# A change to a kernel

A Trainium2 kernel in Tile. Each change is traced through the code before it is run; then its result is given, and at the end why.

## The inputs

From the reference program:

~~~python
D_MODEL = 2048
BATCH = 1
SEQ = 256
DEPTH = 1
SSM_WIDTH = D_MODEL // 2
SSM_GROUP = 16
SSM_GROUPS = SSM_WIDTH // SSM_GROUP
SSM_STATE = 64
ATTN_WIDTH = D_MODEL - SSM_WIDTH
HEAD_DIM = 128
N_HEADS = ATTN_WIDTH // HEAD_DIM
DILATED_BRANCHES = ((128, 1), (512, 4), (2048, 16))
FFN_HIDDEN = ((8 * D_MODEL + 3 * 256 - 1) // (3 * 256)) * 256
IN_PROJ_WIDTH = SSM_WIDTH + 3 * ATTN_WIDTH
N_MOD = 6
DT_MIN = 1e-3
DT_MAX = 1e-1
NORM_EPS = 1e-6
MASK_VALUE = -1e30
DEPTH_2 = 2
GRID_W = 64
CTX_LEN = 256
ROPE_THETA = 10000.0
Q_BLOCK = 128
LN_EPS = 1e-6
RMS_EPS = 1e-6
A_HEADS = 8
A_Q_LORA = 768
A_KV_LORA = 512
A_NOPE = 128
A_ROPE = 64
A_V = 128
A_SCALE = (A_NOPE + A_ROPE) ** -0.5
B_HEADS = 8
B_KV_HEADS = 2
B_GROUP = B_HEADS // B_KV_HEADS
B_HEAD_DIM = 128
B_SCALE = B_HEAD_DIM ** -0.5
A_WIDTH = A_HEADS * A_V
B_WIDTH = B_HEADS * B_HEAD_DIM
ATTN_WIDTH_2 = A_WIDTH + B_WIDTH
C_EXPAND = 2
C_WIDTH = C_EXPAND * D_MODEL
C_GROUPS = 16
N_EVEN = (DEPTH_2 + 1) // 2
def setup_inputs(seed=0):
    out = dict(first_inputs(seed))
    for name, value in second_inputs(seed + 1).items():
        if name != "x":
            out[name + "_2"] = value
    return out
def setup_inputs(seed=0):
    import zlib
    import numpy as np
    out = dict(_drawn_inputs(seed))
    spreads = {}
    factors = {'norm1_w': 8.0,
     'ssm_a_re': 64.0,
     'ssm_a_im': 64.0,
     'ssm_log_dt': 64.0,
     'ssm_b_re': 64.0,
     'ssm_b_im': 64.0,
     'ssm_c_re': 64.0,
     'ssm_c_im': 64.0,
     'q_norm_w': 8.0,
     'k_norm_w': 8.0,
     'norm2_w': 8.0,
     'ctx_2': 8.0,
     'c_ctx_2': 5.682,
     'ada_b_2': 8.0,
     'ln_b_2': 4.135,
     'w_in_attn_2': 3.416,
     'wq_b_2': 8.0,
     'q_lora_norm_2': 8.0,
     'kv_lora_norm_2': 8.0,
     'wkv_b_2': 5.081,
     'q_norm_b_2': 24.734,
     'k_norm_b_2': 26.119,
     'w_out_attn_2': 3.517}
    for name, (base, spread) in spreads.items():
        noise = np.random.default_rng([zlib.crc32(name.encode()), seed]).standard_normal(out[name].shape)
        drawn = base * np.exp(spread * noise) if base else spread * noise
        out[name] = __import__('jax').numpy.asarray(drawn.astype(out[name].dtype))
    for name, factor in factors.items():
        out[name] = (out[name] * factor).astype(out[name].dtype)
    return out
~~~

## The kernel

This version passes the check below. Parts that the changes do not touch are left out, as marked.

~~~python
from contextlib import ExitStack
import concourse.bass as bass
import concourse.tile as tile
from concourse import mybir
from concourse._compat import with_exitstack
F32 = mybir.dt.float32
F32R = mybir.dt.float32r
I32 = mybir.dt.int32
AF = mybir.ActivationFunctionType
ALU = mybir.AluOpType
AX = mybir.AxisListType
PSUM = bass.MemoryType.PSUM
D = 2048
ND = D // 128
HID = 5632
EPS = 1e-6
ALPHA = 2.0 ** 0.5
# ... lines 18 to 24 stand in the diff
        self.hi_t = []
        self.lo_t = []
    def hi(self, k, t):
        return self.hi_t[k // self.per][:, k % self.per, t * 128:(t + 1) * 128]
    def lo(self, k, t):
        return self.lo_t[k // self.per][:, k % self.per, t * 128:(t + 1) * 128]
class Lane:
    def __init__(self, gen):
        self.gen = gen
        self.debt = 0.0
        self.marks = set()
        self.done = False
        self.hold = None
    def _next(self):
        try:
            r = next(self.gen)
        except StopIteration:
            self.done = True
            return
        if isinstance(r, str):
            self.marks.add(r)
        else:
            self.debt -= r
    def advance(self, amount):
        if self.done:
            return
        self.debt += amount
        while self.debt > 0 and not self.done and self.hold not in self.marks:
            self._next()
        self.debt = min(self.debt, 0.0)
# ... lines 55 to 62 left out
def kernel_body(ctx: ExitStack, tc: tile.TileContext, A, out, stop=None, dump=None):
    nc = tc.nc
    V, S, G, PE, SY = nc.vector, nc.scalar, nc.gpsimd, nc.tensor, nc.sync
    const = ctx.enter_context(tc.tile_pool(name="const", bufs=1))
    wp = ctx.enter_context(tc.tile_pool(name="wp", bufs=1))
    sl = ctx.enter_context(tc.tile_pool(name="sl", bufs=1))
    wk = ctx.enter_context(tc.tile_pool(name="wk", bufs=1))
    pp = ctx.enter_context(tc.tile_pool(name="pp", bufs=1, space=PSUM))
    dp = ctx.enter_context(tc.tile_pool(name="dp", bufs=1, space=bass.MemoryType.DRAM))
    NSLAB = 19 - T["raw"]
    NRAW = T["raw"]
    SIDE = T["side"]
# ... lines 75 to 78 left out
    def slab(shape, dt=F32):
        return sl.tile(shape, dt, name=uname("sl"), tag="sl", bufs=NSLAB)
# ... lines 81 to 87 left out
    def ps_mm():
        return pp.tile([128, 512], F32, name=uname("mm"), tag="mm", bufs=4)
    def ps_tp():
        return pp.tile([128, 512], F32, name=uname("tp"), tag="tp", bufs=2)
    def ps_at():
        return pp.tile([128, 512], F32, name=uname("at"), tag="at", bufs=2)
# ... lines 94 to 97 left out
    def mm(o, l, r, start, stop):
        PE.matmul(o, l, r, start=start, stop=stop)
# ... lines 100 to 110 left out
    S.activation(out=condT[:, 0:16], in_=pc0[:, 0:16], func=AF.Silu)
# ... lines 112 to 119 left out
        V.tensor_scalar(out=w, in0=src, scalar1=float(scale), scalar2=EPS, op0=ALU.mult, op1=ALU.add)
        V.tensor_scalar(out=yi, in0=w.bitcast(I32), scalar1=1, scalar2=None, op0=ALU.logical_shift_right)
        V.tensor_scalar(out=yi, in0=yi, scalar1=-1, scalar2=0x5F3759DF, op0=ALU.mult, op1=ALU.add)
        V.tensor_scalar(out=w, in0=w, scalar1=-0.5, scalar2=None, op0=ALU.mult)
# ... lines 124 to 134 left out
    def split(src, hi, lo):
        S.copy(hi, src)
        V.tensor_sub(lo, src, hi.bitcast(F32))
    def transposes(src, n, nt, evac):
        cpb = 512 // (nt * 128)
        for c0 in range(0, n, cpb):
# ... lines 141 to 152 left out
    def raw_tile(src, n):
        raw = wp.tile([128, 2, 512], F32, name=uname("raw"), tag="raw", bufs=NRAW)
        SY.dma_start(raw[:, :, 0:n], src.rearrange("(k p) n -> p k n", p=128))
        return raw
    def full_tile(src, n):
        tag = "wh" if count[0] % 2 else "wl"
        raw = wp.tile([128, 2, 512], F32, name=uname(tag), tag=tag, bufs=3)
        SY.dma_start(raw[:, :, 0:n], src.rearrange("(k p) n -> p k n", p=128))
        return raw
    def wtile(W, r, cols, n, ns=None):
        raw = wp.tile([128, 2, 512], F32, name=uname("raw"), tag="raw", bufs=NRAW)
        o = 0
        for c, m in cols:
            SY.dma_start(raw[:, :, o:o + m], W[r:r + 256, c:c + m].rearrange("(k p) n -> p k n", p=128))
            o += m
        if ns:
            wh, wl = ns([128, 2, 512], F32R), ns([128, 2, 512], F32R)
        else:
            wh = wp.tile([128, 2, 512], F32R, name=uname("wh"), tag="wh", bufs=3)
            wl = wp.tile([128, 2, 512], F32R, name=uname("wl"), tag="wl", bufs=3)
        split(raw[:, :, 0:n], wh[:, :, 0:n], wl[:, :, 0:n])
        return wh, wl
    def gemm_full(act, W, c0, n, nk):
        ps = [ps_mm() for _ in range(2)]
        for k2 in range(0, nk, 2):
            raw = full_tile(W[k2 * 128:(k2 + 2) * 128, c0:c0 + n], n)
            for kk in range(2):
                k = k2 + kk
                for t in range(2):
                    mm(ps[t][:, 0:n], act[k // 4][:, k % 4, t * 128:(t + 1) * 128], raw[:, kk, 0:n],
                       k == 0, k == nk - 1)
            tick()
        return ps
    def gemm(parts, W, r0, nk, c0, n, korder=None, stagger=0, ns=None, lead=0, between=None):
        ps = [ps_mm() for _ in parts]
        cols = c0 if isinstance(c0, list) else [(c0, n)]
        ks = korder or list(range(nk))
        held = []
        def products(k2, wh, wl, a, t, o):
            for k in (k2, k2 + 1):
                mm(o[:, 0:n], a.hi(k, t), wh[:, k % 2, 0:n], k == ks[0], False)
                mm(o[:, 0:n], a.hi(k, t), wl[:, k % 2, 0:n], False, False)
                mm(o[:, 0:n], a.lo(k, t), wh[:, k % 2, 0:n], False, k == ks[-1])
        for i, k2 in enumerate(ks[0::2]):
            extra = nk // 2 - stagger <= i < nk // 2 - 3 or i < lead - 3
            held.append((k2, *wtile(W, r0 + k2 * 128, cols, n, ns if extra else None)))
            if lead - 1 <= i < nk // 2 - stagger or i == nk // 2 - 1:
                for (a, t), o in zip(parts, ps):
                    for h in held:
                        products(*h, a, t, o)
                    if i == lead - 1 and t == 0:
                        between()
                held = []
            tick()
        return ps
    def ada_acc():
        return wp.tile([128, 1024], F32, name=uname("acc"), tag="acc", bufs=2)
    def ada_add(acc, raw, vec, kk, first=False):
        c = condT[:, vec + kk:vec + kk + 1]
        if first:
            V.tensor_scalar(out=acc, in0=raw, scalar1=c, scalar2=None, op0=ALU.mult)
        else:
            V.scalar_tensor_tensor(out=acc, in0=raw, scalar=c, in1=acc, op0=ALU.mult, op1=ALU.add)
    def ada_col(acc, n):
        b = ps_tp()
        for j in range(n):
            mm(b[:, j:j + 1], acc[:, j * 128:(j + 1) * 128], ones[:, 0:1], True, True)
# ... lines 220 to 228 left out
    def ada_gen(W, bc, col0, vecs, accs, row=False):
# ... lines 230 to 234 left out
        for kk in range(ND):
            raw = wp.tile([128, 2, 512], F32, name=uname("raw"), tag="raw", bufs=NRAW)
            rf = raw.rearrange("p k n -> p (k n)")
# ... lines 238 to 248 left out
    def ada_cols(accs, outs, add, mul=None):
        b = ps_tp()
        for j in range(2 * len(accs)):
            mm(b[32 * j:32 * j + 32], e0, accs[j // 2][:, (j % 2) * 512:(j % 2 + 1) * 512], True, True)
        cols = ada_turn(b, 512, 64 * len(accs))
        for i, (d, c0, bc) in enumerate(outs):
# ... lines 255 to 260 left out
    def ada_row(accs, dst):
        b = ps_tp()
        for j in range(4):
            mm(b[32 * j:32 * j + 32], e0, accs[j // 2][:, (j % 2) * 512:(j % 2 + 1) * 512], True, True)
# ... lines 265 to 268 left out
        for h in range(2):
            dst[h] = slab([128, 1024])
            SY.dma_start(dst[h], d[h:h + 1].rearrange("o j n -> o (j n)").to_broadcast([128, 1024]))
    def ada_quad(b, W, r, c0, n, last):
        m = 1024 // n
        raws = []
        for q in range(0, 4, m):
            raw = wp.tile([128, m, n], F32, name=uname("raw"), tag="raw", bufs=NRAW)
            SY.dma_start(raw, W[(r + q) * 128:(r + q + m) * 128, c0:c0 + n].rearrange("(k p) n -> p k n", p=128))
            raws.append(raw)
            yield 1.0
        for j in range(4):
            mm(b[32 * j:32 * j + 32, 0:n], cz[:, r + j], raws[j // m][:, j % m], r == 0, last)
    def ada_pe(W, i, chunks, dst, add, mul=None):
        for c in chunks:
            b = ps_mm()
            for r in range(0, ND, 4):
                yield from ada_quad(b, W, r, i * D + c * 512, 512, r == ND - 4)
            cols = ada_turn(b, 512, 128)
            o = dst[:, c * 4:c * 4 + 4]
            bc = i * ND + c * 4
# ... lines 290 to 293 left out
    def colt():
        return const.tile([128, ND], F32, name=uname("col"))
# ... lines 296 to 301 left out
    def ada_all():
        def cols(W, bc, i, v, dst, add):
            accs = [ada_acc() for _ in range(2)]
            yield from zipped(*(ada_gen(W, bc, i * D + h * 1024, [v], [accs[h]]) for h in range(2)))
            ada_cols(accs, [(dst, 8 * h, bc + i * ND + 8 * h) for h in range(2)], add)
# ... lines 307 to 311 left out
        def half(W, i, dst, add, mul):
            acc = ada_acc()
            yield from ada_gen(W, 0, i * D, [C_C], [acc])
            ada_cols([acc], [(dst, 0, i * ND)], add, mul)
        def cols1(i, dst, add, mul):
            return zipped(half(w_ada, i, dst, add, mul), ada_pe(w_ada, i, (2, 3), dst, add, mul))
# ... lines 318 to 324 left out
        for dsts, i, add in (((shl, shc), 0, 0.0), ((scl, scc), 1, 1.0)):
            for h in range(2):
                accs = [ada_acc() for _ in range(2)]
                yield from ada_gen(aw[0], 96, i * D + h * 1024, [C_C2, C_CC], accs)
                ada_cols(accs, [(d, 8 * h, 96 + i * ND + 8 * h) for d in dsts], add)
# ... lines 330 to 337 left out
    lanes["ada"] = Lane(ada_all())
    rate["ada"] = 0.0
    def add_split(act, src, ns):
        h = ns(src.shape, F32R)
        l = ns(src.shape, F32R)
        split(src, h, l)
        act.hi_t.append(h)
        act.lo_t.append(l)
    def modulated(xn, s_col, sh_col, ns=slab):
        act = Act(4)
        for c in range(0, ND, 4):
            modulate(act, xn, s_col, sh_col, ns, c)
        return act
    def modulated2(xn, s_col, sh_col, ns, dve):
        act = Act(4)
        for _ in range(4):
            act.hi_t.append(ns([128, 4, 256], F32R))
            act.lo_t.append(ns([128, 4, 256], F32R))
        def make(t):
            for g in range(4):
# ... lines 358 to 361 left out
                for c in range(4):
                    k = 4 * g + c
                    c_ = slice(c * 128, (c + 1) * 128)
                    if c >= 4 - dve:
                        V.tensor_scalar(out=f[:, c_], in0=b[:, c_], scalar1=s_col[:, k:k + 1],
                                        scalar2=sh_col[:, k:k + 1], op0=ALU.mult, op1=ALU.add)
                    else:
                        S.activation(out=f[:, c_], in_=b[:, c_], func=AF.Identity,
                                     scale=s_col[:, k:k + 1], bias=sh_col[:, k:k + 1])
                t_ = slice(t * 128, (t + 1) * 128)
                split(f.rearrange("p (c n) -> p c n", c=4), act.hi_t[g][:, :, t_], act.lo_t[g][:, :, t_])
        make(0)
        return act, lambda: make(1)
    def modulate(act, xn, s_col, sh_col, ns, k0):
        cur = {}
        def evac(b, c0, m):
            if c0 == 0:
                cur["f"] = slab([128, 4, 256])
            for c in range(m):
                k = k0 + c0 + c
                S.activation(out=cur["f"][:, c0 + c], in_=b[:, c], func=AF.Identity,
                             scale=s_col[:, k:k + 1], bias=sh_col[:, k:k + 1])
        transposes(lambda c, t: xn(k0 + c, t), 4, 2, evac)
        add_split(act, cur["f"], ns)
    b1 = ExitStack()
    sp = b1.enter_context(tc.tile_pool(name="sp", bufs=1))
    negd = sp.tile([128, 384], F32)
    cnt = sp.tile([128, 384], F32)
    maskb = sp.tile([128, 6], F32)
    cz = sp.tile([128, ND, 32], F32)
    V.memset(cz, 0.0)
    S.copy(cz[:, :, 0], condT[:, 0:16])
    def load_x(src, t, h):
# ... lines 395 to 401 stand in the diff
        s32 = pool32.pop
        are, aim = s32(), s32()
        SY.dma_start(are, A["ssm_a_re"][0].rearrange("(gg g2) n -> gg (g2 n)", g2=2))
        SY.dma_start(aim, A["ssm_a_im"][0].rearrange("(gg g2) n -> gg (g2 n)", g2=2))
        dtl = sp.tile([32, 2], F32, name=uname("dt"))
        SY.dma_start(dtl, A["ssm_log_dt"].rearrange("o (gg g2) -> (o gg) g2", g2=2))
        dt = sp.tile([32, 2], F32, name=uname("dt"))
        S.activation(out=dt, in_=dtl, func=AF.Exp)
        def tt(i0, i1, op, o=None):
            o = s32() if o is None else o
            V.tensor_tensor(out=o, in0=i0, in1=i1, op=op)
            return o
        def ts(i0, a, op0, b=None, op1=None, o=None):
            o = s32() if o is None else o
            if b is None:
                V.tensor_scalar(out=o, in0=i0, scalar1=a, scalar2=None, op0=op0)
            else:
                V.tensor_scalar(out=o, in0=i0, scalar1=a, scalar2=b, op0=op0, op1=op1)
            return o
        mag, ang = s32(), s32()
        for g in range(2):
            c = slice(64 * g, 64 * g + 64)
            V.tensor_scalar(out=mag[:, c], in0=are[:, c], scalar1=dt[:, g:g + 1], scalar2=None, op0=ALU.mult)
            V.tensor_scalar(out=ang[:, c], in0=aim[:, c], scalar1=dt[:, g:g + 1], scalar2=None, op0=ALU.mult)
        S.activation(out=mag, in_=mag, func=AF.Exp)
        trig = []
        BIG = 12582912.0
        for quarter in (0.25, 0.0):
            k = ts(ang, 1.0 / TWO_PI, ALU.mult, quarter, ALU.add)
# ... lines 431 to 440 left out
            trig.append(tt(r, mag, ALU.mult, o=r))
# ... lines 442 to 446 left out
        V.reciprocal(out=den, in_=den)
# ... lines 448 to 472 left out
        V.tensor_scalar(out=co[:, 1, 0], in0=co[:, 0, 1], scalar1=-1.0, scalar2=None, op0=ALU.mult)
# ... lines 474 to 476 left out
        def products(half):
            gs = slice(16 * half, 16 * half + 16)
            prt = [slab([128, 4, 256]) for _ in range(2)]
            pr = [prt[j // 4][:, j % 4] for j in range(8)]
            prs.append(pr)
            bre, bim = bb[:, half, 0], bb[:, half, 1]
# ... lines 483 to 497 left out
        def expand(half):
            ex = sp.tile([128, 2, 16, 128], F32, name=uname("ssm_h"), tag="ssm_h")
            for comp in range(2):
                e = ex[:, comp].rearrange("p k (j g c) -> p k j g c", j=4, g=2)
                for j in range(4):
                    for g in range(2):
                        S.activation(out=e[:, :, j, g], in_=prs[half][2 * j + comp].rearrange("p (g c) -> p g c", c=16),
                                     func=AF.Copy, scale=maskb[:, g:g + 1])
                yield 0.5
            ct = slab([128, 2, 4, 128])
            for comp in range(2):
                cx = w2([128, 4, 2, 64], "wb")
                for g in range(2):
                    S.activation(out=cx[:, :, g], in_=cn[:, comp, 4 * half:4 * half + 4], func=AF.Copy,
                                 scale=maskb[:, 2 + 2 * comp + g:3 + 2 * comp + g])
                b = ps_tp()
                for kk in range(4):
                    PE.transpose(b[:, kk * 128:(kk + 1) * 128], cx[:, kk].rearrange("p g n -> p (g n)"), ident)
# ... lines 516 to 518 left out
            V.tensor_tensor(out=cc[:, :, 16 * half:16 * half + 16], in0=c_[:, :, :, 0], in1=c_[:, :, :, 1], op=ALU.add)
            bt = sp.tile([128, 2, 16, 128], F32, name=uname("ssm_b"), tag="ssm_b", bufs=2)
            bls.append(bt)
# ... lines 522 to 529 left out
            for kk in range(4):
                for comp in range(2):
                    for i in range(4):
                        mm(b[32 * i:32 * i + 32, kk * 128:(kk + 1) * 128], ct[:, comp, kk, 32 * i:32 * i + 32],
# ... lines 534 to 543 left out
            V.tensor_tensor(out=dg, in0=ident[0:32, 0:32].unsqueeze(1).to_broadcast(shape),
                            in1=d32[:, half].rearrange("p k i -> p (k i)").unsqueeze(2).to_broadcast(shape), op=ALU.mult)
# ... lines 546 to 555 left out
            l2s.append(l2)
        def inputs(half, us, h):
            for comp in range(2):
                for q in range(2):
                    b = ps_at()
                    for g in range(8):
                        mm(b[:, g * 64:(g + 1) * 64], bls[half][:, comp, 8 * q + g], us[:, 8 * q + g], True, True)
                    copy = S.copy if q else V.tensor_copy
                    copy(h[:, comp, 16 * half + 8 * q:16 * half + 8 * q + 8, 1:65], b.rearrange("p (g n) -> p g n", n=64))
# ... lines 565 to 575 left out
        def powers():
# ... lines 577 to 580 left out
            for r in range(4):
                nxt = slab([128, 2, 32, 16])
# ... lines 583 to 589 left out
                cur = nxt
                for half in range(2):
                    o = l1[half].rearrange("p q k (r g c) -> p q k r g c", r=4, g=2)
                    for g in range(2):
                        S.activation(out=o[:, :, :, r, g], in_=cur[:, :, 16 * half:16 * half + 16], func=AF.Copy,
                                     scale=maskb[:, g:g + 1])
            l1s.extend(l1)
        def outputs(half, us, h):
            for ip in range(2):
                b = ps_at()
                for il in range(2):
                    for k in range(4):
                        g = 4 * k + 2 * ip + il
                        o = b[:, (il * 4 + k) * 64:(il * 4 + k + 1) * 64]
                        mm(o, l2s[half][:, g].rearrange("p r c -> p (r c)"), us[:, g], True, False)
                        for comp in range(2):
                            mm(o, l1s[half][:, comp, g], h[:, comp, 16 * half + g, 0:64], False, comp == 1)
                for il in range(2):
                    i = 2 * ip + il
                    for r in range(4):
                        copy = V.tensor_copy if r % 2 else S.copy
                        copy(uT[half][32 * i:32 * i + 32, :, r:256:4],
                             b[32 * r:32 * r + 32, il * 256:(il + 1) * 256].rearrange("p (k n) -> p k n", n=64))
                yield 1.0
        d32 = sp.tile([32, 2, 4, 4], F32, name="ssm_d")
        for i in range(4):
            V.tensor_copy(d32[:, :, :, i], colv[32 * i:32 * i + 32, C_D:C_D + 8].rearrange("p (h k) -> p h k", h=2))
        cc = slab([128, 2, 32, 16])
        l1s = []
        for half in range(2):
# ... lines 620 to 638 stand in the diff
    def ada_tiles(g, i, dst):
        k0, k1 = groups[g]
        n = 128 * (k1 - k0)
        m = 1024 // n
        acc = (w2([128, 512]) if i else ada_acc())[:, 0:n]
        c0 = i * D + k0 * 128
        for r in range(0, ND, m):
            raw = wp.tile([128, m, n], F32, name=uname("raw"), tag="raw", bufs=NRAW)
            SY.dma_start(raw, w_ada[r * 128:(r + m) * 128, c0:c0 + n].rearrange("(k p) n -> p k n", p=128))
            for kk in range(m):
                ada_add(acc, raw[:, kk], C_C, r + kk, r + kk == 0)
            yield
        b = ada_col(acc, k1 - k0)
        o = dst[:, k0:k1]
        V.tensor_tensor(out=o, in0=b[:, 0:k1 - k0], in1=bcol[:, i * ND + k0:i * ND + k1], op=ALU.add)
        if i == 1:
            V.scalar_tensor_tensor(out=o, in0=o, scalar=1.0, in1=colv[:, C_N1 + k0:C_N1 + k1],
                                   op0=ALU.add, op1=ALU.mult)
# ... lines 657 to 669 stand in the diff
            for n in range(2):
                h_products(ups[n], k2, n, 0, ND - 1)
                yield
    def qkv_tiles(n, g0, g1, bank):
        k0, k1 = groups[g0][0], groups[g1 - 1][1]
        o = [bank() for _ in range(2)]
        for k2 in range(k0, k1, 2):
            h_products(o, k2, n + 2, k0, k1 - 1)
            yield
        if g0 == 0:
            qkv[n] = slab([128, 2, 512])
        for t in range(2):
            d = qkv[n][:, t]
            if g0 == 0:
                S.copy(d, o[t])
            else:
                V.tensor_tensor(out=d, in0=o[t], in1=d, op=ALU.add)
    def in_tiles(g):
        yield from u_tiles(g)
        for n in SIDE[g]:
            yield from qkv_tiles(n, g, g + 1, ps_at)
    def turns(*gens):
        first, others = gens[0], list(gens[1:])
        for _ in first:
            for g in others:
                next(g, None)
            tick()
        for g in others:
            for _ in g:
                tick()
    xT = []
    xs = [[load_x(A["x"], t, h) for h in range(2)] for t in range(2)]
    first = zipped(ada_tiles(0, 0, sh1), ada_tiles(0, 1, sc1))
    ss = small([128, 2, 4], "ssx")
    for t in range(2):
        for h in range(2):
            for q in range(2):
                junk = junk_tile()
                S.activation(out=junk, in_=xs[t][h][:, q * 512:(q + 1) * 512], func=AF.Square,
                             accum_out=ss[:, t, 2 * h + q:2 * h + q + 1])
    s1 = small([128, 2], "s1")
    V.tensor_reduce(out=s1, in_=ss, axis=AX.X, op=ALU.add)
    r = rsqrt(s1, 1.0 / D, [128, 2])
    next(first)
    next(first)
    rd = w2([128, 2, 128], "wc")
    for t in range(2):
        S.activation(out=rd[:, t], in_=ident, func=AF.Copy, scale=r[:, t:t + 1])
    for c0 in range(0, ND, 2):
        b = ps_tp()
        for c in range(2):
            for t in range(2):
                o = (c * 2 + t) * 128
                k = c0 + c
                mm(b[:, o:o + 128], xs[t][k // 8][:, (k % 8) * 128:(k % 8 + 1) * 128], rd[:, t], True, True)
        if c0 % 4 == 0:
            xT.append(slab([128, 4, 256]))
        S.copy(xT[-1][:, c0 % 4:c0 % 4 + 2], b.rearrange("p (c n) -> p c n", c=2))
    for _ in first:
        pass
    bb = slab([128, 2, 2, 256])
    cn = slab([128, 2, 8, 64])
    def params():
# ... lines 733 to 745 left out
            yield
        SY.dma_start(rows[0:96, 128:256], A["ada_b_2"].rearrange("o (r p) -> (o r) p", p=128))
        yield
        pcol = ps_tp()
        PE.transpose(pcol[:, 0:128], rows[:, 0:128], ident)
        PE.transpose(pcol[:, 128:256], rows[:, 128:256], ident)
        S.copy(colv[:, C_N2:NCOL], pcol[:, C_N2:NCOL])
        S.copy(bcol[:, 96:192], pcol[:, 128:224])
        S.activation(out=condT[:, 16:48], in_=pcol[:, 16:48], func=AF.Silu)
        S.mul(qsc, pcol[:, C_QN:C_QN + 1], float(128.0 ** -0.5))
        SY.dma_start(maskb, A["k_mask"])
        for i, n in enumerate(("re", "im")):
            for half in range(2):
                SY.dma_start(bb[:, half, i].rearrange("p (g c) -> p g c", c=16),
                             A["ssm_b_" + n][0, 32 * half:32 * half + 32].rearrange("(gg g2) n c -> (g2 n) gg c", g2=2))
            SY.dma_start(cn[:, i], A["ssm_c_" + n][0].rearrange("(kk g) c n -> (g c) kk n", g=8))
            yield
        SY.dma_start(negd, A["k_negd"])
        SY.dma_start(cnt, A["k_cnt"])
    lanes["ssm"] = Lane(ssm())
    rate["ssm"] = 0.0
    lanes["ssm"].hold = "prep"
    ups = [[ps_mm() for _ in range(2)] for _ in range(2)]
    qkv = [None] * 6
    turns(ada_group(1), in_tiles(0), params())
    rate["ssm"] = T["ssm0"]
    rate["ada"] = T["ada0"]
    for g in range(2, len(groups)):
        turns(ada_group(g), in_tiles(g - 1))
    lanes["ssm"].until("prep")
# ... lines 776 to 793 stand in the diff
            tick()
    def normed(i, nt):
        src = qkv[2 * i + nt]
        col = (qsc, colv[:, C_KN:C_KN + 1])[i]
        for t in range(2):
            ss = small([128, 4], "ssh")
            for hd in range(4):
                junk = junk_tile()[:, 0:128]
                S.activation(out=junk, in_=src[:, t, hd * 128:(hd + 1) * 128], func=AF.Square,
                             accum_out=ss[:, hd:hd + 1])
            r = rsqrt(ss, 1.0 / 128, [128, 4], "rh")
            for hd in range(4):
                S.activation(out=src[:, t, hd * 128:(hd + 1) * 128], in_=src[:, t, hd * 128:(hd + 1) * 128],
                             func=AF.Copy, scale=r[:, hd:hd + 1])
        o = slab([128, 4, 256])
        def ev_qk(b, c0, m):
# ... lines 810 to 816 stand in the diff
        mm(b[:, 0:256], qt[:, 128:256], kt, True, True)
        mm(b[:, 256:384], qt[:, 0:128], kt[:, 0:128], True, True)
        s = w2([128, 384], "wb")
        V.scalar_tensor_tensor(out=s, in0=negd, scalar=float(2.0 ** -(hd + 1)), in1=b[:, 0:384],
                               op0=ALU.mult, op1=ALU.add)
        nm = small([128, 2], "nm2")
        V.tensor_reduce(out=nm[:, 0:1], in_=s[:, 0:256], axis=AX.X, op=ALU.max, negate=True)
        V.tensor_reduce(out=nm[:, 1:2], in_=s[:, 256:384], axis=AX.X, op=ALU.max, negate=True)
        ls = small([128, 2], "ls2")
        for j, c in ((0, slice(0, 256)), (1, slice(256, 384))):
            S.activation(out=s[:, c], in_=s[:, c], func=AF.Exp, bias=nm[:, j:j + 1])
            V.scalar_tensor_tensor(out=s[:, c], in0=s[:, c], scalar=1.0, in1=cnt[:, c],
                                   op0=ALU.mult, op1=ALU.mult, accum_out=ls[:, j:j + 1])
        rl = small([128, 2], "rl2")
        V.reciprocal(out=rl, in_=ls)
        for j, c in ((0, slice(0, 256)), (1, slice(256, 384))):
            S.activation(out=s[:, c], in_=s[:, c], func=AF.Copy, scale=rl[:, j:j + 1])
        return s
    def values(hd, s):
        vt = [qkv[4 + hd // 4][:, t, (hd % 4) * 128:(hd % 4 + 1) * 128] for t in range(2)]
        pb = ps_tp()
        PE.transpose(pb[:, 0:128], s[:, 256:384], ident)
        PE.transpose(pb[:, 128:256], s[:, 0:128], ident)
        PE.transpose(pb[:, 256:384], s[:, 128:256], ident)
        pT = w2([128, 384], "wc")
        S.copy(pT, pb[:, 0:384])
        ob = ps_tp()
# ... lines 844 to 851 stand in the diff
        rest(2 + nt)
        kT = normed(1, nt)
        rest(4 + nt)
        heads = range(4 * nt, 4 * nt + 4)
        s = scores(heads[0], qT, kT)
        for hd in heads:
            tick(T["hf"])
            nxt = scores(hd + 1, qT, kT) if hd != heads[-1] else None
            tick(T["hf"])
            values(hd, s)
            s = nxt
    w_out = A["w_out"][0]
    x = [slab([128, 1024]) for _ in range(4)]
# ... lines 865 to 871 stand in the diff
        dump("mixed0", x[0])
    lanes["ssm"].finish()
    rate["ada"] = T["ada2"]
    ysp, z = Act(4), Act(4)
    for i in range(2):
        S.activation(out=yT[i], in_=yT[i], func=AF.Gelu_apprx_tanh)
        add_split(ysp, yT[i], slab)
    if dump:
        dump("ygelu", yT[0].rearrange("p k n -> p (k n)"))
    for nt in range(2):
        ps = gemm([(ysp, 0), (ysp, 1)], A["ssm_w_glu"][0], 0, 8, nt * 512, 512)
        sg = [w2([128, 512]) for _ in range(2)]
        for t in range(2):
            S.activation(out=sg[t], in_=ps[t], func=AF.Sigmoid)
        zt = slab([128, 4, 256])
        def ev_z(b, c0, m):
            V.tensor_tensor(out=zt[:, c0:c0 + m], in0=b, in1=yT[nt][:, c0:c0 + m], op=ALU.mult)
        transposes(lambda c, t: sg[t][:, c * 128:(c + 1) * 128], 4, 2, ev_z)
        add_split(z, zt, slab)
    lanes["ada"].until("g1")
    ssq = [small([128, 4], "ssq") for _ in range(2)]
    xn = []
    for nt in range(4):
        ps = gemm([(z, 0), (z, 1)], w_out, 0, 8, nt * 512, 512, stagger=3 * (nt == 3))
        for t in range(2):
            m_ = xq(t, nt)
            xin = w2([128, 512])
            SY.dma_start(xin, A["x"][0, t * 128:(t + 1) * 128, nt * 512:(nt + 1) * 512])
            V.tensor_tensor(out=m_, in0=ps[t], in1=m_, op=ALU.add)
            V.tensor_tensor(out=m_, in0=m_, in1=rq(g1, nt), op=ALU.mult)
# ... lines 902 to 904 left out
            if nt == 3:
# ... lines 906 to 908 left out
                o = [slab([128, 1024]) for _ in range(2)]
# ... lines 910 to 915 left out
                xn.append(o)
    lanes["ada"].until("m2")
    lanes["ada"].debt = -T["db"][0]
    del lanes["ssm"]
# ... lines 920 to 930 left out
    def scaled(xv, t, r, sub, dst=None):
        o = dst or [slab([128, 1024]) for _ in range(2)]
        for nt in range(4):
# ... lines 934 to 936 left out
    def ln_apply(xv, stats, dst=None):
        o = []
        for t in range(2):
# ... lines 940 to 942 left out
            o.append(scaled(xv, t, r, mv[:, 0:1], dst and dst[t]))
        return o
    def bstats(xv):
        res = []
        for t in range(2):
# ... lines 948 to 950 left out
            res.append(s_)
        return res
    h2, rest2 = modulated2(lambda c, t: xn[t][c // 8][:, (c % 8) * 128:(c % 8 + 1) * 128], sc2, sh2, slab2, T['md'][0])
    def context(act):
        cx = [[load_x(A["ctx_2"], t, h) for h in range(2)] for t in range(2)]
        cv = lambda t, nt: cx[t][nt // 2][:, (nt % 2) * 512:(nt % 2 + 1) * 512]
        yield 2.0
        for t in range(2):
# ... lines 959 to 966 left out
            scaled(cv, t, r, mv[:, 0:1], cx[t])
            yield 1.5
        for c in range(0, ND, 4):
            modulate(act, lambda c, t: cx[t][c // 8][:, (c % 8) * 128:(c % 8 + 1) * 128], scc, shc, slab2, c)
            yield 3.0
    rate["ada"] = 0.5
    wg, wu, wd = A["w_ffn_gate"][0], A["w_ffn_up"][0], A["w_ffn_down"][0]
    base = 0
    for np_, parts in enumerate((6, 5)):
        gT = Act(4)
        for j in range(base, base + parts):
            ps = gemm([(h2, 0), (h2, 1)], wg, 0, ND, j * 512, 512, ns=slab2, lead=T['ld'][0] * (j == 0), between=rest2)
# ... lines 979 to 981 left out
            ps = gemm([(h2, 0), (h2, 1)], wu, 0, ND, j * 512, 512)
            for t in range(2):
                V.tensor_tensor(out=sg[t], in0=sg[t], in1=ps[t], op=ALU.mult)
            ns = slab2 if j - base < 4 else slab
            gh, gl_ = ns([128, 4, 256], F32R), ns([128, 4, 256], F32R)
            gT.hi_t.append(gh)
            gT.lo_t.append(gl_)
# ... lines 989 to 992 left out
        if np_ == 0:
            lanes["ada"].until("g2")
        last = np_ == 1
        if last:
            lanes["ada"].until("ml")
            hc = Act(4)
            lanes["cx"] = Lane(context(hc))
            rate["cx"] = T["cx"]
        st = [wk.tile([128, 4, 6], F32, name=uname("bst"), tag="bst", bufs=6) for _ in range(2)]
        for nt in range(4):
            ps = gemm([(gT, 0), (gT, 1)], wd, base * 512, parts * 4, nt * 512, 512)
            for t in range(2):
# ... lines 1005 to 1007 left out
                if last:
# ... lines 1009 to 1017 left out
    lanes["cx"].finish()
# ... lines 1019 to 1021 left out
    ckv = [slab([128, 2, 512]) for _ in range(2)]
    kvb = [slab([128, 2, 512]) for _ in range(2)]
    kpe = s2.tile([128, 4, 2, 64], F32, name="kpe")
    def keys(i, parts):
        ps = gemm(parts, wi, 0, ND, 768, 512)
        for t in range(2):
            S.copy(ckv[i][:, t], ps[t])
        ps = gemm(parts, wi, 0, ND, [(1280, 64), (2368, 256)], 320)
# ... lines 1030 to 1032 left out
        ps = gemm(parts, wi, 0, ND, 2624, 256)
# ... lines 1034 to 1038 left out
    qb = [slab([128, 1024]) for _ in range(2)]
    for nt in range(2):
        ps = gemm(two, wi, 0, ND, 1344 + nt * 512, 512)
        for t in range(2):
            S.copy(qb[t][:, nt * 512:(nt + 1) * 512], ps[t])
    cq = [slab([128, 768]) for _ in range(2)]
    for c0, n in ((0, 512), (512, 256)):
        ps = gemm(two, wi, 0, ND, c0, n)
# ... lines 1047 to 1062 left out
        V.tensor_tensor(out=t1, in0=x1, in1=si_, op=ALU.mult)
        V.tensor_tensor(out=t2, in0=x2, in1=si_, op=ALU.mult)
        V.tensor_tensor(out=x1, in0=x1, in1=co_, op=ALU.mult)
        V.tensor_tensor(out=x2, in0=x2, in1=co_, op=ALU.mult)
        V.tensor_tensor(out=x1, in0=x1, in1=t2, op=ALU.subtract)
        V.tensor_tensor(out=x2, in0=x2, in1=t1, op=ALU.add)
# ... lines 1069 to 1071 left out
        for i, c0 in enumerate(range(0, n, w)):
# ... lines 1073 to 1080 left out
        V.tensor_scalar(out=src, in0=src, scalar1=rsqrt(s1, 1.0 / n, [128, 1]), scalar2=None, op0=ALU.mult)
    def scaled_act(act, dst_h, dst_l, b, c, col):
        S.activation(out=dst_h, in_=b, func=AF.Copy, scale=col)
        V.scalar_tensor_tensor(out=dst_l, in0=b, scalar=col, in1=dst_h.bitcast(F32), op0=ALU.mult, op1=ALU.subtract)
# ... lines 1085 to 1097 left out
    def prep():
# ... lines 1099 to 1127 left out
    ym = Act(4)
    ymh, yml = [None] * 4, [None] * 4
    gaT = [None] * 4
    def gate(nt):
        ps = gemm(two, wi, 0, ND, 2880 + nt * 512, 512)
# ... lines 1133 to 1135 left out
        g = gaT[nt] = slab([128, 4, 256])
# ... lines 1137 to 1141 left out
        V.tensor_reduce(out=nm, in_=b, axis=AX.X, op=ALU.max)
        V.tensor_scalar(out=nm, in0=nm, scalar1=-float(scale), scalar2=None, op0=ALU.mult)
        p = w2([128, 512], tag)
        ls = small([128, 1], "ls")
        S.activation(out=p, in_=b, func=AF.Exp, scale=float(scale), bias=nm, accum_out=ls)
        V.reciprocal(out=ls, in_=ls)
        V.tensor_scalar(out=p, in0=p, scalar1=ls, scalar2=None, op0=ALU.mult)
        return p
    def weighted(hd, ps_, vt):
        if hd % 4 == 0:
            ymh[hd // 4] = slab2([128, 4, 256], F32R)
            yml[hd // 4] = slab2([128, 4, 256], F32R)
        pT = []
        for t in range(2):
# ... lines 1156 to 1158 left out
            pT.append(w2([128, 512], "wc"))
            S.copy(pT[t], pb)
        ob = ps_tp()
        for t in range(2):
            for k in range(4):
                mm(ob[:, t * 128:(t + 1) * 128], vt(k), pT[t][:, k * 128:(k + 1) * 128], k == 0, k == 3)
        yf = w2([128, 256])
        V.tensor_tensor(out=yf, in0=ob[:, 0:256], in1=gaT[hd // 4][:, hd % 4], op=ALU.mult)
        split(yf, ymh[hd // 4][:, hd % 4], yml[hd // 4][:, hd % 4])
    pending = []
    def flush():
        if pending:
            hd, p, vt = pending.pop(0)
            weighted(hd, p, vt)
    ckT, cqT = Act(2), Act(4)
    def latent():
        for i in range(2):
            ckT.hi_t.append(slab2([128, 2, 512], F32R))
            ckT.lo_t.append(slab2([128, 2, 512], F32R))
        def ev_ck(b, c0, m):
            scaled_act(ckT, ckT.hi_t[c0 // 2][:, c0 % 2], ckT.lo_t[c0 // 2][:, c0 % 2], b[:, 0], c0,
                       colv[:, C_KL + c0:C_KL + c0 + 1])
        transposes(lambda c, t: ckv[t // 2][:, t % 2, c * 128:(c + 1) * 128], 4, 4, ev_ck)
        for i, n in ((0, 4), (1, 2)):
            cqT.hi_t.append(slab2([128, n, 256], F32R))
            cqT.lo_t.append(slab2([128, n, 256], F32R))
        def ev_cq(b, c0, m):
            for c in range(m):
                k = c0 + c
                scaled_act(cqT, cqT.hi_t[k // 4][:, k % 4], cqT.lo_t[k // 4][:, k % 4], b[:, c], k,
# ... lines 1189 to 1200 left out
    def latent_kv(nt):
        ps = gemm(tok4, wkv, 0, 4, nt * 512, 512)
        knT[nt] = slab2([128, 2, 512])
        stg = [w2([128, 2, 256]) for _ in range(2)]
        for t in range(4):
            p4 = ps[t].rearrange("p (h two e) -> p h two e", h=2, two=2)
            S.copy(va[t][:, 2 * nt:2 * nt + 2], p4[:, :, 1])
            S.copy(stg[t // 2][:, t % 2].rearrange("p (h e) -> p h e", h=2), p4[:, :, 0])
        def ev_kn(b, c0, m):
            S.copy(knT[nt][:, c0:c0 + m], b)
        transposes(lambda c, t: stg[t // 2][:, t % 2, c * 128:(c + 1) * 128], 2, 4, ev_kn)
    def latent_q(nt):
        ps = gemm(tok2, wq, 0, 6, nt * 384, 384)
        stg = []
        for t in range(2):
# ... lines 1216 to 1221 left out
            stg.append(s_)
# ... lines 1223 to 1229 left out
        transposes(lambda c, t: stg[t][:, c * 128:(c + 1) * 128], 3, 2, ev_qn)
    def heads_b():
        for hd in range(8):
            p, g = [], hd // 4
            for t in range(2):
                b = ps_at()
                mm(b, qbT[g][:, hd % 4, t * 128:(t + 1) * 128], kbT[:, g], True, True)
                p.append(probs(b, B_SCALE, "wb" if hd % 2 else "wd"))
                yield 1.0
            flush()
            pending.append((8 + hd, p, lambda k, g=g: kvb[k // 2][:, k % 2, 256 + 128 * g:384 + 128 * g]))
            yield 1.0
    def heads_a(nt):
        p = [[], []]
        for t in range(2):
            q_ = slice(t * 128, (t + 1) * 128)
            b = [ps_at() for _ in range(2)]
            for i in range(2):
                mm(b[i], qnT[nt // 2][:, 2 * (nt % 2) + i, q_], knT[nt][:, i], True, False)
            for i in range(2):
                r_ = slice(64 * i, 64 * i + 64)
                mm(b[i], qpT[r_, nt, q_], kpT[r_], False, True)
# ... lines 1252 to 1255 left out
            for i in range(2):
                p[i].append(probs(b[i], A_SCALE, "wb" if i else "wd"))
            yield 1.0
        pending.extend((2 * nt + i, p[i], lambda k, i=i: va[k][:, 2 * nt + i]) for i in range(2))
    lanes["at"] = Lane(prep())
    rate["at"] = T["prep"]
# ... lines 1262 to 1265 left out
    rate["at"] = T["hb"]
# ... lines 1267 to 1269 left out
    va = [slab([128, 8, 128]) for _ in range(4)]
    for nt in range(4):
# ... lines 1272 to 1274 left out
    lanes["ada"].hold = None
    qpT = slab2([128, 4, 256])
    rate["at"] = T["ha"]
    for nt in range(4):
# ... lines 1279 to 1285 left out
    def norm_rows(i):
        res = []
        for src in (A["ln_g_2"], A["ln_b_2"]):
            r = [slab([128, 1024]) for _ in range(2)]
            for h in range(2):
                SY.dma_start(r[h], src[i:i + 1, h * 1024:(h + 1) * 1024].to_broadcast([128, 1024]))
            res.append(r)
        return res
    def residual(ps, nt, t, grow, stats, scale=ALPHA):
        tmp = w2([128, 512], "wb")
        V.tensor_tensor(out=tmp, in0=ps[t], in1=rq(grow, nt), op=ALU.mult)
# ... lines 1297 to 1302 left out
    def post_norm(t, stats, rows_, after=None):
        lg, lb = rows_
        mv = small([128, 2], "mv")
        V.bn_aggr(out=mv, in_=stats[t])
        r = rsqrt(mv[:, 1:2], 1.0, [128, 1])
        sm = small([128, 4], "sm")
        for nt in range(4):
            v = xq(t, nt)
            V.scalar_tensor_tensor(out=v, in0=v, scalar=mv[:, 0:1], in1=rq(lg, nt), op0=ALU.subtract, op1=ALU.mult)
        for nt in range(4):
# ... lines 1313 to 1318 left out
    def ln_sums(t, sm):
        m = small([128, 2], "lnm")
        V.tensor_reduce(out=m[:, 0:1], in_=sm, axis=AX.X, op=ALU.add)
        V.tensor_scalar(out=m[:, 0:1], in0=m[:, 0:1], scalar1=-1.0 / D, scalar2=None, op0=ALU.mult)
        sq = small([128, 4], "lnq")
        for nt in range(4):
# ... lines 1325 to 1327 left out
        V.tensor_reduce(out=v, in_=sq, axis=AX.X, op=ALU.add)
        r = rsqrt(v, 1.0 / D, [128, 1])
        V.tensor_tensor(out=m[:, 1:2], in0=m[:, 0:1], in1=r, op=ALU.mult)
        o = [slab([128, 1024]) for _ in range(2)]
        for nt in range(4):
# ... lines 1333 to 1335 left out
    ym.hi_t, ym.lo_t = ymh, yml
    lanes["ada"].until("gl")
# ... lines 1338 to 1340 left out
    for nt in range(4):
        if nt == 3:
            lanes["ada"].until("mf")
            lanes["ada"].hold = "mf"
        ps = gemm([(ym, 0), (ym, 1)], A["w_out_attn_2"][0], 0, ND, nt * 512, 512,
                  korder=list(range(8, 16)) + list(range(8)), stagger=T["stg"][0] * (nt == 3), ns=slab2)
# ... lines 1347 to 1352 left out
    V.bn_aggr(out=mv, in_=bst1)
    xn.append(scaled(xq, 1, rsqrt(mv[:, 1:2], 1.0, [128, 1]), mv[:, 0:1]))
    lanes["ada"].hold = None
    lanes["ada"].debt = -T["db"][1]
# ... lines 1357 to 1362 left out
    hf_, restf = modulated2(lambda c, t: xn[t][c // 8][:, (c % 8) * 128:(c % 8 + 1) * 128], scf, shf, slab2, T['md'][1])
    dfh, dfl = slab2([128, 4, 256], F32R), slab([128, 4, 256], F32R)
    for i in range(2):
        tab = w2([128, 2, 256], "wc")
        SY.dma_start(tab, A["k_dft"][:, i])
        split(tab, dfh[:, 2 * i:2 * i + 2], dfl[:, 2 * i:2 * i + 2])
# ... lines 1369 to 1377 left out
    for half in range(2):
        if half:
            lanes["ada"].finish()
# ... lines 1381 to 1383 left out
        yf_ = Act(4)
        for nt in range(4):
            col = half * 2048 + nt * 512
            ps = gemm(two, wf, 0, ND, col, 512, ns=slab2, lead=T['ld'][1] * (half == nt == 0), between=restf)
            uh = [wk.tile([128, 512], F32R, name=uname("wa"), tag="wa", bufs=BUFS["wa"]) for _ in range(2)]
            ul = [wk.tile([128, 512], F32R, name=uname("wc"), tag="wc", bufs=BUFS["wc"]) for _ in range(2)]
            for t in range(2):
                split(ps[t], uh[t], ul[t])
            ps = gemm(two, wf, 0, ND, 4096 + col, 512)
# ... lines 1393 to 1395 left out
            ath, atl = slab([128, 2, 512], F32R), slab([128, 2, 512], F32R)
            for dc in range(2):
                b = ps_at()
                for grp in range(2):
                    o = b[:, grp * 256:(grp + 1) * 256]
                    c_ = slice(grp * 256 + dc * 128, grp * 256 + dc * 128 + 128)
                    for t in range(2):
                        mm(o, uh[t][:, c_], dfh[:, t], t == 0, False)
                        mm(o, uh[t][:, c_], dfl[:, t], False, False)
                        mm(o, ul[t][:, c_], dfh[:, t], False, t == 1)
                b2_ = b.rearrange("p (g n) -> p g n", g=2)
                for n0, n1, o0, o1 in ((0, 129, 0, 258), (129, 256, 258, 512)):
                    h, l = (a[:, dc, o0:o1].rearrange("p (g n) -> p g n", g=2) for a in (ath, atl))
                    split(b2_[:, :, n0:n1], h, l)
            gate_t = []
            for c0 in range(0, 4, 2):
# ... lines 1412 to 1416 left out
                gate_t.append(b.rearrange("p (m n) -> p m n", m=2))
            b, b128 = ps_at(), ps_at()
            for o, i, c_ in ((b[:, 0:258], 0, slice(0, 258)), (b[:, 258:512], 1, slice(258, 512))):
                for dc in range(2):
                    h, l = (a[:, 2 + dc, i * 128:(i + 1) * 128] for a in (dfh, dfl))
                    mm(o, h, ath[:, dc, c_], dc == 0, False)
                    mm(o, l, ath[:, dc, c_], False, False)
                    mm(o, h, atl[:, dc, c_], False, dc == 1)
            for dc in range(2):
                mm(b128[0:1, 0:258], alt, ath[:, dc, 0:258], dc == 0, False)
                mm(b128[0:1, 0:258], alt, atl[:, dc, 0:258], False, dc == 1)
# ... lines 1428 to 1430 left out
            yy = slab([128, 4, 256])
# ... lines 1432 to 1443 left out
        last = half == 1
        if last:
            rows1 = norm_rows(1)
            st = [wk.tile([128, 4, 6], F32, name=uname("bst"), tag="bst", bufs=6) for _ in range(2)]
        else:
            part = [slab([128, 2, 512]) for _ in range(4)]
        for nt in range(4):
            ps = gemm([(yf_, 0), (yf_, 1)], wof, half * 2048, ND, nt * 512, 512,
                      stagger=T["stg"][1] * (last and nt == 3), ns=slab2)
            for t in range(2):
                if not last:
                    S.copy(part[nt][:, t], ps[t])
                    continue
# ... lines 1457 to 1460 left out
_INS = ["x", "c", "w_ada", "b_ada", "norm1_w", "w_in", "ssm_a_re", "ssm_a_im", "ssm_log_dt", "ssm_b_re",
        "ssm_b_im", "ssm_c_re", "ssm_c_im", "ssm_d", "ssm_w_glu", "q_norm_w", "k_norm_w", "w_out", "norm2_w",
# ... lines 1463 to 1521 left out
~~~

## The check

Each version is built for the chip and then run in the instruction-level simulator with its race detector on. The run must end, and the outputs must be finite and agree with the reference within bounds. A version can fail by a data race, a semaphore race, a deadlock, NaN or inf, wrong values, a read of memory that it has not written, or a refusal by the build. The simulator fills memory that was never written with NaN and refuses most reads of bytes that still belong to an earlier tile. Tile gives a tile its slot at its first write; tiles of one tag take their slots in the order in which the code first writes them, while other ready work may be reordered; a deadlock over slots is found when the kernel is built.

## Change 1, to the kernel above

~~~diff
--- before.py
+++ after.py
@@ -18,7 +18,7 @@
 A_SCALE = 192.0 ** -0.5
 B_SCALE = 128.0 ** -0.5
 TWO_PI = 6.283185307179586
-T = dict(groups=((0, 2), (2, 6), (6, 10), (10, 14), (14, 16)), db=(0, 6), hf=0.5, raw=5, sl=14, side=[[0, 1, 2, 3], [0, 1, 2, 3], [0, 1, 2], [0, 1, 2], []], ada0=0.0, ada=1.8, ssm0=0.6, ssm=5, md=(2, 2), ld=(3, 3), stg=(7, 7), r1=(0, 0), ada2=0.2, prep=1.6, hb=0.75, ha=1.5, cx=0.6)
+T = dict(xs=(), rs=1, groups=((0, 2), (2, 6), (6, 10), (10, 14), (14, 16)), db=(0, 6), hf=0.5, raw=5, sl=14, side=[[0, 1, 2, 3], [0, 1, 2, 3], [0, 1, 2], [0, 1, 2], []], ada0=0.0, ada=1.8, ssm0=0.6, ssm=5, md=(2, 2), ld=(3, 3), stg=(7, 7), r1=(0, 0), ada2=0.2, prep=1.6, hb=0.75, ha=1.5, cx=0.6)
 class Act:
     def __init__(self, per):
         self.per = per
@@ -395,7 +395,7 @@
         xt = slab([128, 1024])
         SY.dma_start(xt, src[0, t * 128:(t + 1) * 128, h * 1024:(h + 1) * 1024])
         return xt
-    uT = []
+    uT, us = [], []
     def ssm():
         big = sp.tile([32, 16, 128], F32, name=uname("ssm_h"), tag="ssm_h")
         pool32 = [big[:, i] for i in range(16)]
@@ -620,19 +620,13 @@
             yield from products(half)
             yield from expand(half)
         yield "prep"
-        us = [slab([128, 16, 64]) for _ in range(2)]
         h = sp.tile([128, 2, 32, 65], F32, name=uname("ssm_h"), tag="ssm_h")
         G.memset(h[:, :, :, 0:1], 0.0)
         for half in range(2):
-            for j in range(4):
-                for i in range(4):
-                    copy = V.tensor_copy if i % 2 else S.copy
-                    copy(us[half][32 * j:32 * j + 32].rearrange("p (k i) n -> p i k n", i=4)[:, i],
-                         uT[half][32 * i:32 * i + 32, :, 3 - j:256:4])
-            yield 0.7
             yield from inputs(half, us[half], h)
         yield from zipped(scan(h), powers())
         for half in range(2):
+            uT.append(slab([128, 4, 256]))
             yield from outputs(half, us[half], h)
     w_in = A["w_in"][0]
     groups = T['groups']
@@ -657,13 +651,36 @@
             for k in range(k0, k1):
                 S.activation(out=xT[k // 4][:, k % 4], in_=xT[k // 4][:, k % 4], func=AF.Identity,
                              scale=sc1[:, k:k + 1], bias=sh1[:, k:k + 1])
+            if g in T['xs']:
+                x_split(k0, k1)
     def ada_group(g):
         return zipped(ada_tiles(g, 0, sh1), ada_tiles(g, 1, sc1))
     def h_products(o, k2, n, first, last):
-        raw = full_tile(w_in[k2 * 128:(k2 + 2) * 128, n * 512:(n + 1) * 512], 512)
+        if k2 not in xh:
+            raw = full_tile(w_in[k2 * 128:(k2 + 2) * 128, n * 512:(n + 1) * 512], 512)
+            for k in (k2, k2 + 1):
+                for t in range(2):
+                    mm(o[t], xT[k // 4][:, k % 4, t * 128:(t + 1) * 128], raw[:, k % 2], k == first, k == last)
+            return
+        wh, wl = wtile(w_in, k2 * 128, [(n * 512, 512)], 512)
         for k in (k2, k2 + 1):
             for t in range(2):
-                mm(o[t], xT[k // 4][:, k % 4, t * 128:(t + 1) * 128], raw[:, k % 2], k == first, k == last)
+                h, l = (a[:, k % 2, t * 128:(t + 1) * 128] for a in (xh[k2], xl[k2]))
+                mm(o[t], h, wh[:, k % 2], k == first, False)
+                mm(o[t], h, wl[:, k % 2], False, False)
+                mm(o[t], l, wh[:, k % 2], False, k == last)
+    xh, xl, xs_ = {}, {}, {}
+    def x_split(k0, k1):
+        for k in range(k0, k1, 2):
+            if k in xh:
+                continue
+            if k // 4 not in xs_:
+                xs_[k // 4] = slab([128, 4, 256], F32R)
+            c = slice(k % 4, k % 4 + 2)
+            f, h = xT[k // 4][:, c], xs_[k // 4][:, c]
+            S.copy(h, f)
+            V.tensor_sub(f.bitcast(F32R), f, h.bitcast(F32))
+            xh[k], xl[k] = h, f.bitcast(F32R)
     def u_tiles(g):
         k0, k1 = groups[g]
         for k2 in range(k0, k1, 2):
@@ -776,18 +793,24 @@
     lanes["ssm"].hold = None
     rate["ssm"] = 0.0
     turns(in_tiles(len(groups) - 1))
-    uT += [slab([128, 4, 256]) for _ in range(2)]
     yT = uT
     for nt in range(2):
+        us.append(slab([128, 16, 64]))
         ust = [w2([128, 512]) for _ in range(2)]
         for t in range(2):
             S.copy(ust[t], ups[nt][t])
         def ev_u(b, c0, m):
-            S.copy(uT[nt][:, c0:c0 + m], b)
+            for j in range(4):
+                for i in range(4):
+                    copy = V.tensor_copy if i % 2 else S.copy
+                    copy(us[nt][32 * j:32 * j + 32].rearrange("p (k i) n -> p i k n", i=4)[:, i, c0:c0 + m],
+                         b[32 * i:32 * i + 32, :, 3 - j:256:4])
         transposes(lambda c, t: ust[t][:, c * 128:(c + 1) * 128], 4, 2, ev_u)
     rate["ada"] = T["ada"]
     rate["ssm"] = T["ssm"]
     lanes["ssm"].advance(0.01)
+    if T['rs']:
+        x_split(0, ND)
     def rest(n):
         done = sum(n in SIDE[g] for g in range(len(groups)))
         for _ in qkv_tiles(n, done, len(groups), ps_mm):
@@ -810,7 +833,7 @@
             S.activation(out=o[:, c0:c0 + m], in_=b, func=AF.Copy, scale=col)
         transposes(lambda c, t: src[:, t, c * 128:(c + 1) * 128], 4, 2, ev_qk)
         return o
-    ya = []
+    yas = Act(4)
     def scores(hd, qT, kT):
         qt, kt = qT[:, hd % 4], kT[:, hd % 4]
         b = ps_tp()
@@ -844,8 +867,9 @@
         mm(ob[:, 0:256], vt[0], pT[:, 0:256], True, False)
         mm(ob[:, 128:256], vt[1], pT[:, 256:384], False, True)
         if hd % 4 == 0:
-            ya.append(slab([128, 4, 256]))
-        S.copy(ya[-1][:, hd % 4], ob[:, 0:256])
+            yas.hi_t.append(slab([128, 4, 256], F32R))
+            yas.lo_t.append(slab([128, 4, 256], F32R))
+        split(ob[:, 0:256], yas.hi_t[-1][:, hd % 4], yas.lo_t[-1][:, hd % 4])
     for nt in range(2):
         rest(nt)
         qT = normed(0, nt)
@@ -865,7 +889,7 @@
     xq = lambda t, nt: x[nt][:, t * 512:(t + 1) * 512]
     rq = lambda g, nt: g[nt // 2][:, (nt % 2) * 512:(nt % 2 + 1) * 512]
     for nt in range(4):
-        ps = gemm_full(ya, w_out[1024:2048], nt * 512, 512, 8)
+        ps = gemm([(yas, 0), (yas, 1)], w_out, 1024, 8, nt * 512, 512)
         for t in range(2):
             S.copy(xq(t, nt), ps[t])
     if dump:
~~~

### Trace

1. Hunks in order.
 - `T` gains `xs=()` and `rs=1`; `raw=5` is unchanged.
 - `us` becomes an outer list beside `uT`.
 - `ssm()` loses its own `us` slabs and the rearranging copies; it now appends `uT` slabs just before `outputs`.
 - `ada_tiles` may call `x_split`; `h_products` gains an F32R path through `wtile` (tags "raw", "wh", "wl").
 - `x_split` takes "sl" slabs for `xs_` and overwrites `xT` in place.
 - The `ev_u` loop fills `us[nt]` from PSUM (tag "tp").
 - `x_split(0, ND)` runs after `lanes["ssm"].advance(0.01)`.
 - `ya` becomes `yas`, two F32R slabs per four heads, consumed by `gemm`.

2. `T` and `ada_tiles`. With `xs=()`, `g in T['xs']` is false for every g, so nothing is split during `turns`. `xh` stays empty through `in_tiles(4)`, and those products keep the F32 path. `xh` is assigned after `h_products` is defined but before any call, so the name is bound. Only the later call under `T['rs']` fills it.

3. `us` in the lane. Does the lane read `us[half]` before it exists? `lanes["ssm"].hold = "prep"` stops it at the mark. After `hold = None` comes `rate["ssm"] = 0.0`, so the ticks of `turns(in_tiles(4))` give it nothing. Both `us.append` calls precede `advance(0.01)`, which is the first resumption printed. The removed block only moved data, so the name is bound and the data written.

4. `ev_u` indices. For nt=2 token tiles `cpb` is 512/256 = 2, so c0 is 0 and 2 with m=2. The destination `us[nt][32j:32j+32]` is [32, 16, 64]; rearranged it is [32, 4, 4, 64], and `[:, i, c0:c0+m]` gives [32, 2, 64]. The source `b[32i:32i+32, :, 3-j:256:4]` is [32, 2, 64].
 - First trip, j=0, i=0: columns 3, 7, ..., 255.
 - Middle trip, j=2, i=1: partitions 32..63 go to 64..95, columns 1, 5, ....
 - Last trip, j=3, i=3: columns 0, 4, ..., 252.
 These are the values that the removed copies took through `uT`. All 16 (j, i) pairs over both c0 cover the whole slab. ScalarE and VectorE alternate on one PSUM bank. The Trainium skill's PSUM page says that two engines in one bank and quadrant collide, reads included; both access the same "tp" tile, and Tile orders same-bank accesses of two engines within a tile. Each copy has a single 4-byte PSUM input, which is legal.

5. `uT` on the lane side. `outputs` writes `uT[half][32i:..., :, r:256:4]` for i 0..3 and r 0..3, which covers all 128 partitions and 256 columns. `yT = uT` is the same list object. `lanes["ssm"].finish()` precedes `yT[i]`, so both entries exist by then.

6. `x_split` arithmetic. k runs 0, 2, ..., 14; `xs_` gets keys 0..3. At k=14, `xs_[3]` receives columns 2..3. `S.copy(h, f)` rounds into F32R, then `V.tensor_sub(f.bitcast(F32R), f, h.bitcast(F32))` writes the remainder at the addresses it reads. Both inputs start at partition 0. The u products, the remaining readers of the full `xT`, were issued earlier and are ordered by the overwrite dependency. Values hold.

7. `h_products`, F32R path. `rest(0)`: `done` counts groups 0..3, so it is 4 and k2=14 alone. `first`=14 and `last`=15; start falls on k=14 with h·wh, stop on k=15 with l·wh. For n=4, `done`=0 and k2 runs 0..14. `o[0]` and `o[1]` are separate banks, so neither start clears the other. `l` was written through an F32R view, so its bytes are rounded. No fault in these flags or banks.

8. Slab slots. `NSLAB = 19 - T["raw"]` = 14. Which "sl" tiles are live at `x_split(0, ND)`?
 - `xT`: appended at c0 = 0, 4, 8, 12, so 4. The `rest` calls still read them, now as low parts.
 - `qkv`: `SIDE[0]` is [0, 1, 2, 3], and `g0 == 0` creates one slab each, so 4. `normed` and `values`, which come later, read them.
 - `us`: 2, read by `inputs` and by `outputs`.
 - `cc`: 1, made before "prep" and filled in `expand`.
 - `xs_`: 4 new.
 The total is 15 against 14.

9. Is `cc` really live there? The initial `cur` of `powers` lies in lines left out. The printed parts show `cc = slab([128, 2, 32, 16])`, `nxt` of the same shape, and `cur[:, :, 16 * half:16 * half + 16]` sliced as `cc` is when filled. No other printed line reads `cc`, so it feeds the `powers` recurrence, though its reading line is unseen. The old code had xT 4 + qkv 4 + cc 1 + uT 2 + us 2 = 13 at the corresponding place, leaving one slot for the first `nxt`; that agrees with 14.

10. Could `powers` have been issued before `x_split`, freeing `cc`? `advance(0.01)` loops only while `debt > 0`, and debt was capped at zero by `min(self.debt, 0.0)`; the next numeric yield makes it negative. `inputs` for both halves and the `scan`/`powers` pair come after "prep", so at most the first stretch of `inputs` is issued. `x_split` contains no `tick`. All four `xs_` tiles are therefore ahead of every `nxt` in the order of tag "sl".

11. Can any of the 14 held slots free before `xs_[3]` is written?
 - `cc` needs the first `nxt` written, which is later in the same tag.
 - `us[0]` needs `outputs(0)`, whose matmuls need `l1s` and hence the `nxt` slabs of `powers`, also later.
 - `qkv[0]`: `rest(0)` adds k=14, 15 into it, and those products read `xh[14]`, which is `xs_[3]` itself. `qkv[1..3]` are finished by `rest(1)`, `rest(2)` and `rest(3)`, whose products also include k=14 (for n=3, groups 2 to 4).
 - `xT[0..3]` and `xs_[0..2]` are read up to `rest(5)`, where `rest(4)` and `rest(5)` themselves request `qkv[4]` and `qkv[5]` slabs.
 Every release stands behind the waiting write. Reordering other ready work does not help, because each path passes through `xs_[3]` or a later tile of the tag.

12. If `cc` were already dead, xT 4 + xs_ 4 + qkv 4 + us 2 would fill all 14 exactly. The `normed` output could follow once the transposes free `qkv[0]`, since two "tp" banks hold all four blocks. That case is not shown to fail by itself, so the finding leans on step 9.

13. The rest: `yas` takes 4 slabs where `ya` took 2, while `gemm` runs with nk=8, `ks[0]`=0, `ks[-1]`=7 and `ns=None`, and `stagger` and `lead` at 0. `split(ob, ...)` reads one PSUM input in `tensor_sub`, which is legal. Values are sound, but slot pressure grows again.

14. Weighing: indices and flags hold. The fifteenth live slab in a tag of 14 forms a cycle that does not depend on the schedule, and it would be found when slots are allocated at build. The forecast is a deadlock over "sl" slots at `xs_[3]`. The doubt left is the unseen first line of `powers`.

Verdict before the run: it deadlocks (chance of passing: 12 in 100).

### Result

The version deadlocked.

~~~text
DeadlockException: Deadlock detected!
Tile wh_366_1816 (needed by I-1818, InstTensorCopy from kernel.py::136) is waiting for a slot of tag 'wh' of pool 'wp' (bufs=3); all of that tag's slots are held by wh_278_1448, wh_315_1637, wh_352_1761.
Tile sl_274_1439 (needed by I-1440, InstTensorCopy from kernel.py::681) is waiting for a slot of tag 'sl' of pool 'sl' (bufs=14); all of that tag's slots are held by sl_126_590, sl_259_1318, sl_264_1365, sl_271_1424, sl_272_1429, sl_273_1434, sl_37_177, sl_40_190, sl_43_203, sl_46_216, sl_74_320, sl_79_336, sl_84_352, sl_89_368.
Tile raw_439_2093 (needed by I-2094, InstDMACopy from kernel.py::238) is waiting for a slot of tag 'raw' of pool 'wp' (bufs=5); all of that tag's slots are held by raw_365_1814, raw_377_1863, raw_391_1922, raw_413_1997, raw_436_2075.
Tile at_543_2481 (needed by I-2482, InstMatmult from kernel.py::99) is waiting for a slot of tag 'at' of pool 'pp' (bufs=2); all of that tag's slots are held by at_534_2398, at_541_2447.
If the tiles on a line above must be live at the same time, raise bufs= for their tag or give some of them another tag.
  line 1542, in kernel: with _tile.TileContext(nc) as tc:
~~~

## Trying a fix

Steps 8 to 11 found this fault. The `sl` line of the message shows it: `sl_274_1439` is `xs_[3]`, and the 14 holders are four `xT`, four `qkv`, `cc`, two `us` and `xs_[0..2]`. The split halves need storage outside `sl`, since `yas` adds pressure later.

~~~diff
--- before.py
+++ after.py
@@ -664,22 +664,16 @@
             return
         wh, wl = wtile(w_in, k2 * 128, [(n * 512, 512)], 512)
+        hx = w2([128, 2, 256], "wb").bitcast(F32R)
+        lx = w2([128, 2, 256], "wc").bitcast(F32R)
+        split(xT[k2 // 4][:, k2 % 4:k2 % 4 + 2], hx, lx)
         for k in (k2, k2 + 1):
             for t in range(2):
-                h, l = (a[:, k % 2, t * 128:(t + 1) * 128] for a in (xh[k2], xl[k2]))
+                h, l = (a[:, k % 2, t * 128:(t + 1) * 128] for a in (hx, lx))
                 mm(o[t], h, wh[:, k % 2], k == first, False)
                 mm(o[t], h, wl[:, k % 2], False, False)
                 mm(o[t], l, wh[:, k % 2], False, k == last)
-    xh, xl, xs_ = {}, {}, {}
+    xh = set()
     def x_split(k0, k1):
-        for k in range(k0, k1, 2):
-            if k in xh:
-                continue
-            if k // 4 not in xs_:
-                xs_[k // 4] = slab([128, 4, 256], F32R)
-            c = slice(k % 4, k % 4 + 2)
-            f, h = xT[k // 4][:, c], xs_[k // 4][:, c]
-            S.copy(h, f)
-            V.tensor_sub(f.bitcast(F32R), f, h.bitcast(F32))
-            xh[k], xl[k] = h, f.bitcast(F32R)
+        xh.update(range(k0, k1, 2))
     def u_tiles(g):
         k0, k1 = groups[g]
~~~

The halves live only for one pair of k in `wb` and `wc`, so no `xs_` slab exists and 11 slabs are live at `x_split`. With `xT`, three `qkv`, `qT`, `kT`, two `yas` and three of `us` and `uT`, the heads reach 14. The risks are the unseen yields of the lane, which could keep a `powers` slab or the `g1` rows live there, and other users of `wb` and `wc`. A pass is likelier than not. Chance of passing: 73 in 100.

The patched version passed the check.

The run confirms that splitting inside `h_products`, with no `xs_` slab, removes the deadlock; the patched version was not run on a chip. This cures the fault and keeps the F32R products, but gives up the stored halves: each product step splits its pair again. The definition of `w2` is left out, so the room in "wb" and "wc" was a guess.

## Why change 1 failed

The rule comes from how Tile gives slots: tiles of one tag are first written in code order, and a slot is freed only by the last use of its tile. `NSLAB = 19 - T["raw"]` sets the count. Before the change, `h_products` read `xT` directly and only the weights came through `full_tile`, so no second copy of `xT` was held in "sl" while `rest` still had products to do.

On a chip. The build stops while the instructions are being ordered, so no program exists and nothing reaches a chip.

The trace in hindsight. These two details were false, and neither decided the verdict. In step 8, of `normed` and `values`, only `normed` reads the first four `qkv` slabs (`src = qkv[2 * i + nt]` gives 0 to 3), since `values` reads `qkv[4 + hd // 4]`. In step 6 the u products are not the only other readers of the full `xT`: the `qkv_tiles` products of `in_tiles` read it too, and they were also issued earlier.

Steps 8 to 11 decided it. Step 9 rested on left-out lines for `cc`; the refusal with 14 holders makes a live `cc` likely, so the alternative in step 12 did not arise. Step 10 also leaned on unseen yields in `inputs`. Step 13's worry over `yas` did not come true without `xs_`: the patched version keeps those slabs and passes.

The `ev_u` indices of step 4, whose `b` is shaped in left-out lines, and the F32R products of step 7 are both in the patched version, which passes. The overwrite of `xT` in place, judged in step 6, is not in it, so its values remain untested.

To carry over. When a change keeps extra copies of a live operand in a shared slot tag, count the live tiles at each first write in that tag. Where the count passes the number of slots, check whether every release that could make room depends on that write or on a later tile of the tag.
